# A change to a kernel

A Trainium2 kernel in Tile. Each change is traced through the code before it is run; then its result is given, and at the end why.

## The inputs

From the reference program:

~~~python
D_MODEL = 1024
BATCH = 1
SEQ = 512
DEPTH = 1
CHUNK = 128
A_GROUPS = 8
A_WIDTH = 1024
A_GROUP_DIM = A_WIDTH // A_GROUPS
N_HEADS = 8
N_KV_HEADS = 2
HEAD_DIM = 128
IDX_HEADS = 8
IDX_DIM = 64
TOPK_MAX = 256
Q_BLOCK = 128
ROPE_THETA = 500000.0
ROT_DIM = HEAD_DIM // 4
IDX_ROT_DIM = IDX_DIM // 4
D_FF = -(-8 * D_MODEL // (3 * 256)) * 256
EPS = 1e-6
NEG_INF = -1e30
IN_SIZES = (A_WIDTH, A_WIDTH, N_HEADS * HEAD_DIM, N_KV_HEADS * HEAD_DIM,
            N_KV_HEADS * HEAD_DIM, IDX_HEADS * IDX_DIM, IDX_DIM, IDX_HEADS,
            D_MODEL, D_MODEL)
IN_COLS = sum(IN_SIZES)
kernel_name = "hybrid_gated_gmlp_dsa_block"
_drawn_inputs = setup_inputs
def setup_inputs(seed: int = 0) -> dict:
    key = jax.random.key(seed)
    ks = jax.random.split(key, 24)
    f32 = jnp.float32
    nrm = lambda k_, shape, scale: jax.random.normal(k_, shape, f32) * scale
    d = D_MODEL
    x = jax.random.normal(ks[0], (BATCH, SEQ, d), f32)
    c = jax.random.normal(ks[1], (BATCH, d), f32)
    offset = jax.random.randint(ks[2], (BATCH, 1), 0, 1024, dtype=jnp.int32)
    positions = offset + jnp.arange(SEQ, dtype=jnp.int32)[None, :]
    return {
        "x": x,
        "c": c,
        "positions": positions,
        "w_ada": nrm(ks[3], (DEPTH, d, 6 * d), 0.5 * d ** -0.5),
        "b_ada": nrm(ks[4], (DEPTH, 6 * d), 0.02),
        "norm1_g": 1.0 + nrm(ks[5], (DEPTH, d), 0.02),
        "w_in": nrm(ks[6], (DEPTH, d, IN_COLS), d ** -0.5),
        "gmlp_ln_g": 1.0 + nrm(ks[7], (DEPTH, A_WIDTH), 0.02),
        "gmlp_ln_b": nrm(ks[8], (DEPTH, A_WIDTH), 0.02),
        "gmlp_w_s": nrm(ks[9], (DEPTH, A_GROUPS, CHUNK, CHUNK), 0.5 * CHUNK ** -0.5),
        "gmlp_b_s": 1.0 + nrm(ks[10], (DEPTH, A_GROUPS, CHUNK), 0.02),
        "idx_k_ln_g": 1.0 + nrm(ks[11], (DEPTH, IDX_DIM), 0.02),
        "idx_k_ln_b": nrm(ks[12], (DEPTH, IDX_DIM), 0.02),
        "w_proj_a": nrm(ks[13], (DEPTH, A_WIDTH, d), A_WIDTH ** -0.5),
        "w_proj_b": nrm(ks[14], (DEPTH, N_HEADS * HEAD_DIM, d), (N_HEADS * HEAD_DIM) ** -0.5),
        "w_out": nrm(ks[15], (DEPTH, d, d), d ** -0.5),
        "norm2_g": 1.0 + nrm(ks[16], (DEPTH, d), 0.02),
        "w_ffn_in": nrm(ks[17], (DEPTH, d, 2 * D_FF), d ** -0.5),
        "w_ffn_out": nrm(ks[18], (DEPTH, D_FF, d), D_FF ** -0.5),
        "final_norm_g": 1.0 + nrm(ks[19], (d,), 0.02),
    }
def setup_inputs(seed=0):
    import zlib
    import numpy as np
    out = dict(_drawn_inputs(seed))
    spreads = {}
    factors = {'b_ada': 2.858,
     'norm1_g': 8.0,
     'gmlp_ln_g': 8.0,
     'gmlp_ln_b': 8.0,
     'gmlp_b_s': 8.0,
     'idx_k_ln_g': 8.0,
     'idx_k_ln_b': 8.0,
     'norm2_g': 8.0,
     'final_norm_g': 2.837}
    for name, (base, spread) in spreads.items():
        noise = np.random.default_rng([zlib.crc32(name.encode()), seed]).standard_normal(out[name].shape)
        drawn = base * np.exp(spread * noise) if base else spread * noise
        out[name] = __import__('jax').numpy.asarray(drawn.astype(out[name].dtype))
    for name, factor in factors.items():
        out[name] = (out[name] * factor).astype(out[name].dtype)
    return out
~~~

## The kernel

This version passes the check below. Parts that the changes do not touch are left out, as marked.

~~~python
import math
from collections import deque
from contextlib import ExitStack
import concourse.bass as bass
import concourse.tile as tile
from concourse import mybir
from concourse._compat import with_exitstack
F32 = mybir.dt.float32
F32R = mybir.dt.float32r
I32 = mybir.dt.int32
AF = mybir.ActivationFunctionType
OP = mybir.AluOpType
AX = mybir.AxisListType
S = 512
D = 1024
# ... lines 16 to 20 left out
TAKEN = -3.39e38
NEG = -1e30
@with_exitstack
def block_kernel(ctx: ExitStack, tc: tile.TileContext, x, positions, w_ada_t, w_in,
# ... lines 25 to 27 left out
    T, V, A, P, SY = nc.tensor, nc.vector, nc.scalar, nc.gpsimd, nc.sync
    ctx.enter_context(tc.manual_schedule())
    base = ctx.enter_context(tc.tile_pool(name="base", bufs=1))
    psum = ctx.enter_context(tc.tile_pool(name="psum", bufs=1, space=bass.MemoryType.PSUM))
    x, out = x[0], out[0]
    w_in, w_ffn_in, w_ffn_out = w_in[0], w_ffn_in[0], w_ffn_out[0]
    w_pa, w_pb, w_o = w_proj_a[0], w_proj_b[0], w_out[0]
# ... lines 35 to 46 left out
    st = dict(prep=0, limit=1 << 30, stop=1 << 30, ok=set())
# ... lines 48 to 50 left out
    def add_w(src, kts, c0, n, lo=None, where=None):
        stream.append(dict(kind="w", src=src, kts=kts, c0=c0, n=n, lo=lo or V, where=where))
        wseq.append(len(stream) - 1)
        return len(stream) - 1
    def add_s(g, kh):
        stream.append(dict(kind="s", g=g, kh=kh))
        return len(stream) - 1
    def add_m(dma, fn, early=False, mid=True):
        stream.append(dict(kind="m", fn=fn, dma=dma, early=early, mid=not early and mid))
        return len(stream) - 1
    def issue(i):
        e = stream[i]
        if e["kind"] == "m" and e["early"]:
            k = mrot[0]
            mrot[0] += 1
            tag = ("G0", "G1", "S2_2", "S2_3", "k_hi", "k_lo", "v_hi", "v_lo")[k % 8]
            raw = (base if tag in ("S2_2", "S2_3") else mid).tile([128, 1024], F32, name="eraw", tag=tag, bufs=1)
        elif e["kind"] == "m" and e["mid"]:
            raw = (base if e["mid"][0] == "X" else mid).tile([128, 1024], F32, name="mraw", tag=e["mid"], bufs=1)
        else:
            raw = base.tile([128, 1024], F32, name="raw", tag="raw", bufs=RAWB)
        e["raw"] = raw
        if e["kind"] == "m":
            e["dma"](raw)
            return
        if e["kind"] == "s":
            r, c = e["kh"] * 512, 4168 + 256 * e["g"]
            SY.dma_start(raw.rearrange("p (j n) -> p j n", j=4),
                         w_in[r:r + 512, c:c + 256].rearrange("(j p) n -> p j n", p=128))
            return
        k0, nk, n = e["kts"][0], len(e["kts"]), e["n"]
        src = e["src"][k0 * 128:(k0 + nk) * 128, :]
# ... lines 83 to 85 left out
        for c0, cn in (e["c0"] if isinstance(e["c0"], tuple) else ((e["c0"], n),)):
            SY.dma_start(v[:, :, o:o + cn], src[:, c0:c0 + cn].rearrange("(j p) n -> p j n", p=128))
            o += cn
    def prep(i):
        e = stream[i]
        if e["kind"] == "m":
            e["fn"](e["raw"])
            return
        if e["kind"] == "s":
            (ga_c, ga_d)[e["kh"]](e["g"])
            return
        m = len(e["kts"]) * e["n"]
# ... lines 98 to 103 stand in the diff
            pool = base if e["where"].startswith("S1") else ffn[0]
            t = pool.tile([128, 2, 1024], F32R, name="wx", tag=e["where"], bufs=1)
            hi, lo = t[:, 0], t[:, 1]
        if i == W1[0]:
            A.activation(hi[:, :256], e["raw"][:, :256], AF.Copy)
            V.tensor_copy(hi[:, 256:m], e["raw"][:, 256:m])
        else:
            A.activation(hi[:, :m], e["raw"][:, :m], AF.Copy)
        if e["lo"] == "dma":
            A.activation(lo[:, :m], e["raw"][:, :m], AF.Copy, scale=-1.0)
            P.dma_start(lo[:, :m], e["raw"][:, :m], accum_op=OP.add)
        elif e["lo"] == "later":
            e["do"] = lambda: V.tensor_sub(lo[:, :m], e["raw"][:, :m], f(hi[:, :m]))
        else:
            e["lo"].tensor_sub(lo[:, :m], e["raw"][:, :m], f(hi[:, :m]))
        chunk[i] = (e["view"](hi), e["view"](lo))
    def ensure(upto):
        upto = min(upto, len(stream) - 1, st["limit"] - 1, st["stop"] - 1)
        while True:
            for i in range(st["prep"], min(st["prep"] + 16, len(stream), st["limit"])):
# ... lines 124 to 127 left out
                elif stream[i]["kind"] != "m" or not stream[i]["mid"]:
                    break
            if st["prep"] > upto:
                break
            prep(st["prep"])
            st["prep"] += 1
    def room(i):
        e = stream[i]
        pend = stream[st["prep"]:i]
        if e["kind"] == "m" and e["early"]:
            return sum(p["kind"] == "m" for p in pend) < 8
        if e["kind"] == "m" and e["mid"]:
            if e["mid"] in ("A1", "A2", "G0", "X2", "X3"):
                return (e["mid"] in st["ok"] and len(pend) <= 3
# ... lines 142 to 162 left out
    for i in (3, 2, 1):
        base.tile([128, 8], F32, name="m8", tag=f"m8_{i}", bufs=1)
    base.tile([128, 8], F32, name="mx", tag="mx", bufs=3)
    base.tile([128, 64], F32, name="fill")
    s2a = base.tile([128, 16 + 2048], F32R, name="s2a")
    hraw = base.tile([128, 128 + 4096], F32, name="hraw", tag="s2b", bufs=1)
    s2b = []
    cb = base.tile([128, 1024], F32, name="cb")
    def s2home(k, shift=0, name="s2"):
# ... lines 172 to 174 left out
        if k > 3:
            if not s2b:
                s2b.append(base.tile([128, 128 + 4096], F32R, name="s2b", tag="s2b", bufs=1))
            o = 128 + 1024 * (k - 4) + shift
            return s2b[0][:, o:o + 1024]
        return base.tile([128, 1024], F32R, name=name, tag=f"S2_{k}", bufs=1)[:, :]
    mid_stack = ExitStack()
    mid = mid_stack.enter_context(tc.tile_pool(name="mid", bufs=1))
# ... lines 183 to 185 left out
        mid.tile([128, 1024], F32, name="eraw", tag=t, bufs=1)
    bst = mid.tile([128, 4, 24], F32, name="bst")
    mid.tile([128, 16], F32, name="fill2")
# ... lines 189 to 191 left out
    mid.tile([128, 1024], F32, name="p0", tag="P0", bufs=1)
    def mod_col(sec, kt):
        o = slice(kt, kt + 1)
        dst, scale, add = ((G1[:, 0, o], 1.0, bsh1[:, o]), (G1[:, 1, o], n1c[:, o], bsc1[:, o]),
                           (Gc[:, 0, o], 1.0, bg1[:, o]), (Gc[:, 1, 8 + kt:9 + kt], 1.0, bsh2[:, o]),
                           (Gc[:, 1, o], n2c[:, o], bsc2[:, o]), (Gc[:, 0, 8 + kt:9 + kt], 1.0, bg2[:, o]))[sec]
        def dma(raw):
            r = sec * D + kt * 128
            (A if sec == 5 else SY).dma_start(raw, w_ada_t[r:r + 128, :])
        def fn(raw):
            V.tensor_tensor_reduce(out=raw, in0=raw, in1=cb, scale=scale, scalar=add, op0=OP.mult, op1=OP.add,
                                   accum_out=dst)
            if sec in (2, 5) and kt % 4 == 3:
                sec_done.append((sec, kt // 4, tick[0] + 2 if sec == 2 else 0))
        return dma, fn
    def group(src, c0, n=256, K=8, mods=None, dma=(), where=None, nm=1, mraw="A2"):
        ids = []
        for k0 in range(0, K, 4):
            ids.append(add_w(src, list(range(k0, min(K, k0 + 4))), c0, n,
                             "dma" if k0 // 4 in dma else V, where.pop(0) if where else None))
            for _ in range(nm if isinstance(nm, int) else nm[k0 // 4]):
                m = next(mods, None) if mods is not None else None
                if m is not None:
                    add_m(*m, mid=mods is mm_ and mraw)
                    if mraw == "A2" and mods is mm_:
                        stream[-1]["mid"] = ("A2", "G0")[mid2[0] % 2]
                        mid2[0] += 1
        return ids
    W1M, W1 = [], []
    mods1 = [iter([mod_col(s, u) for s in (1, 0)]) for u in range(8)]
    for c in "00w11w22w33w44w55w66w77w":
        if c == "w":
            W1.append(add_w(w_in, [len(W1)], ((3072, 256), (2048, 512)), 768, "later"))
        else:
            W1M.append(add_m(*next(mods1[int(c)]), True))
# ... lines 227 to 231 left out
    def addm(tag):
        add_m(*next(mm_), mid=tag)
    W_Q = []
    for g in range(2):
        W_Q.append(group(w_in, 3584 + 256 * g))
        if g == 1:
            addm("X2")
# ... lines 239 to 260 stand in the diff
           ((0, 4, (0, 1)), (0, 6, (4, 5)), (1, 4, (2, 3)), (1, 6, (6, 7)))]
    wh = ["E5", "E6", "E0", "E1"]
    W_F = [group(w_ffn_in, c, where=wh) for c in (0, DFF)]
    st["limit"] = len(stream)
    KZ, KC = ([4, 5, 6, 7, 12, 13, 14, 15, 0, 1], [8, 9, 10, 11, 16, 17, 18, 19, 2, 3]), [20, 21]
    dram = ctx.enter_context(tc.tile_pool(name="dram", bufs=1, space=bass.MemoryType.DRAM))
    wsum = {n: dram.tile([1280, 512], F32, name=f"wsum{n}") for n in (1, 2, 3, 4)}
    W_Z = {}
    def add_z(key, where=(None,) * 5):
        W_Z[key] = []
        for c in range(5):
# ... lines 272 to 275 left out
            W_Z[key].append(add_w(src, [k0, k0 + 1], c0, 512, where=where[c]))
    for key in ((0, 0), 1, 2, (1, 0), 3):
        add_z(key)
    W_FO = [add_w(w_ffn_out, KC, 0, 512, where="E7")]
    add_z(4)
    W_FO.append(add_w(w_ffn_out, KC, 512, 512, where="E0"))
    add_z((1, 1), ((6, 7), (2, 3), "E1", "S1_0", None))
    def wsum_steps():
        def step(c, *moves):
            o = slice(256 * c, 256 * c + 256)
            def fn():
                for n, add, src in moves:
                    if isinstance(src, tuple):
                        k = KZ[src[0]][2 * c] * 128
                        src = w_ffn_out[k:k + 256, 512 * src[1]:512 * src[1] + 512]
                    else:
                        src = wsum[src][o]
                    if add:
                        P.dma_start(wsum[n][o], src, accum_op=OP.add)
                    else:
                        P.dma_start(wsum[n][o], src)
            return fn
# ... lines 298 to 306 left out
    base.tile([128, 112], F32, name="fillx")
    for i in range(4):
        t = base.tile([128, D], F32, name=f"x{i}", tag=f"X{i}", bufs=1)
        SY.dma_start(t, x[i * 128:(i + 1) * 128, :])
        xt.append(t)
        if i == 0:
            SY.dma_start(cst[:, 0:128], consts[:, 0:128])
    base.tile([128, 16], F32, name="filly")
    for i in (*W1M[:2], W1[0]):
        issue(i)
    posi = mid.tile([128, 128], I32, name="posi", tag="A0", bufs=1)
    A.dma_start(posi, positions)
    A.activation(cs, cs, AF.Silu)
    P.memset(mhalf, -0.5)
    def t512(name, dt=F32):
        return base.tile([128, 512], dt, name=name, tag="t512", bufs=3)
    def rstd(dst, src, n, add=EPS):
        P.tensor_scalar(dst, src, add, None, op0=OP.add)
        P.tensor_tensor(dst, dst, mhalf[:, :n], op=OP.pow)
    def split(hi, lo, src):
        A.activation(hi, src, AF.Copy)
        V.tensor_sub(lo, src, f(hi))
    R = mid.tile([128, 6, 128], F32, name="ropes", tag="A1", bufs=1)
    posf, ang, nh, nl, t0 = R[:, 0], R[:, 1], R[:, 2], R[:, 3], R[:, 4]
    chain = []
    ch = chain.append
    ch(lambda: V.tensor_copy(posf, posi))
    ch(lambda: V.tensor_scalar(ang, posf, freq, None, op0=OP.mult))
    ch(lambda: V.tensor_scalar(nl, ang, float(1.0 / (2 * math.pi)), MAGIC, op0=OP.mult, op1=OP.add))
    ch(lambda: V.tensor_scalar(nl, nl, -MAGIC, None, op0=OP.add))
    ch(lambda: V.tensor_scalar(nh, nl, MAGIC * 2048.0, None, op0=OP.add))
    ch(lambda: V.tensor_scalar(nh, nh, -MAGIC * 2048.0, None, op0=OP.add))
    ch(lambda: V.tensor_sub(nl, nl, nh))
    for pi, which in ((0, nh), (0, nl), (1, nh), (1, nl), (2, nh), (2, nl), (3, nh)):
        ch(lambda pi=pi, which=which: V.scalar_tensor_tensor(ang, which, -TWO_PI[pi], ang, op0=OP.mult, op1=OP.add))
# ... lines 342 to 346 left out
    ch(lambda: V.tensor_scalar(nl, nl, -1.0, math.pi / 2, op0=OP.mult, op1=OP.add))
    sn = mid.tile([128, 4, 128], F32, name="sn", tag="A2", bufs=1)
    tab = {"i": mid.tile([128, 2, S], F32, name="tab_i", tag="G2", bufs=1),
           "q": mid.tile([128, 2, S], F32, name="tab_q", tag="G3", bufs=1)}
    P.memset(tab["i"][:, 0], 1.0)
    P.memset(tab["i"][:, 1], 0.0)
    def sines():
        assert not chain
        A.activation(sn[:, 0:3:2], nl[:, None, :].to_broadcast([128, 2, 128]), AF.Sin)
        A.activation(sn[:, 1], ang, AF.Sin, scale=-1.0)
        A.activation(sn[:, 3], ang, AF.Sin)
    def table_dma(kind, b):
        o = slice(b * 128, (b + 1) * 128)
        for h in range(2):
            if kind == "q":
                P.dma_start(tab["q"][h * 16:(h + 1) * 16, :, o], sn[b * 32:b * 32 + 16, 2 * h:2 * h + 2, :])
            else:
                for q in range(2):
                    P.dma_start(tab["i"][q * 64 + h * 8:q * 64 + h * 8 + 8, :, o],
                                sn[b * 32:b * 32 + 16:2, 2 * h:2 * h + 2, :])
    def run_chain(n):
        for _ in range(n):
# ... lines 369 to 372 left out
    for b_ in (bsc1, bsc2):
        V.tensor_scalar(b_, b_, 1.0, None, op0=OP.add)
# ... lines 375 to 377 left out
    def sec_tasks(flush=False, one=False):
        tick[0] += 1
        while sec_done:
# ... lines 381 to 411 left out
    def stage_E(kt, pt):
        g, sh = G1[:, 1, kt:kt + 1], G1[:, 0, kt:kt + 1]
        for o in (slice(0, 256), slice(256, 512)) if kt < 2 else (slice(0, 512),):
            A.activation(hT[kt][0][:, o], pt[:, o], AF.Identity, scale=g, bias=sh)
        hf = hfs[kt] = hraw[:, kt * 512:(kt + 1) * 512]
        A.activation(hf, pt, AF.Identity, scale=g, bias=sh)
    warm = bank(0, "warm")
    def keep_warm(n):
        for _ in range(n):
# ... lines 421 to 426 left out
    def norm1(i):
        A.activation(junk, xt[i], AF.Square, scale=1.0 / 32, accum_out=ss1[:, i:i + 1])
        rstd(ss1[:, i:i + 1], ss1[:, i:i + 1], 1)
    def norm1h(i):
        a, b = ss1[:, i:i + 1], sm[:, 4 + i:5 + i]
        V.tensor_tensor_reduce(out=junk[:, 512:], in0=xt[i][:, 512:], in1=xt[i][:, 512:], scale=1.0 / D, scalar=EPS,
                               op0=OP.mult, op1=OP.add, accum_out=b)
        A.activation(junk[:, :512], xt[i][:, :512], AF.Square, scale=1.0 / 32, accum_out=a)
# ... lines 435 to 437 left out
    def act_scale(i, c):
        A.activation(xt[i][:, c], xt[i][:, c], AF.Copy, scale=ss1[:, i:i + 1])
# ... lines 440 to 470 left out
    for kt in range(8):
        hi, lo = chunk[W1[kt]]
# ... lines 473 to 497 left out
        else:
            ensure(W_Q[0][1])
        run_chain(kt < 4)
        if kt == 4:
            sines()
            SY.dma_start(cst[:, 128:256], consts[:, 128:256])
# ... lines 504 to 508 left out
            for h in range(1, 4):
                SY.dma_start(tab["q"][h * 32:(h + 1) * 32], tab["q"][0:32])
# ... lines 511 to 522 left out
    kf = mid.tile([128, 2, S], F32, name="kf", tag="A0", bufs=1)
# ... lines 524 to 526 left out
    qf = [base.tile([128, 2, S], F32, name=f"qf{g}", tag=f"X{g}", bufs=1) for g in range(2)]
    st["ok"] |= {"X2", "X3"}
    pv = []
    qd = dram.tile([2048, 256], F32, name="qd")
    qdv = qd.rearrange("(h i p) (e n) -> h p e i n", h=4, i=4, e=2)
    qpk = {}
    def q_spill(g):
        if g % 2 == 0:
            qpk[g // 2] = base.tile([128, S], F32, name="qpk", tag="acc", bufs=2)
        for e in range(2):
            k = 32 * (g % 2 * 2 + e)
            P.dma_start(qpk[g // 2][k:k + 32], qf[g][0:32, e])
            P.dma_start(qdv[g][32:128, e], qf[g][32:128, e].rearrange("p (i n) -> p i n", i=4))
    def q_rope(G):
        rope_a(("q", G), qpk[G], "q", 128)
    def q_roped(G):
        rope_b(("q", G))
        for k in range(4):
            h = 4 * G + k
            P.dma_start(qdv[h // 2][0:32, h % 2], qpk[G][32 * k:32 * k + 32].rearrange("p (i n) -> p i n", i=4))
# ... lines 547 to 568 left out
    def k_b(h):
        split(k_hi[:, h], k_lo[:, h], kf[:, h])
    v_hi = mid.tile([128, 4, 256], F32R, name="v_hi", tag="v_hi", bufs=1)
    v_lo = mid.tile([128, 4, 256], F32R, name="v_lo", tag="v_lo", bufs=1)
    kit = mid.tile([128, 4, 64], F32, name="kit", tag="A1", bufs=1)
    kin = mid.tile([128, 4, 128], F32, name="kin", tag="A2", bufs=1)
    wi = mid.tile([128, 4, 8], F32, name="wi")
    mid.tile([128, 96], F32, name="fill")
    rki = sm[:, 8:12]
    def ki_stats():
# ... lines 579 to 584 left out
        for tk in range(4):
            A.activation(wi[:, tk], pv[tk][:, 320:328], AF.Copy, scale=8 ** -0.5)
# ... lines 587 to 598 left out
    def ki_T():
        kp.append(bank(6, "kiT"))
        for tk in range(4):
            T.transpose(kp[0][:, tk * 128:(tk + 1) * 128], kin[:, tk], ident)
    def ki_a():
        p = kp[0]
        kr.append(mid.tile([128, S], F32, name="kr", tag="A1", bufs=1))
        A.activation(kr[0], p, AF.Identity, scale=igc, bias=ibc)
        rope_a("ki", kr[0], "i", 128)
    def ki_b():
        rope_b("ki")
        split(ki_hi, ki_lo, kr[0])
    sco = [mid.tile([128, (i + 1) * 128], F32, name=f"sco{i}", tag=f"sco{i}", bufs=1) for i in range(4)]
# ... lines 612 to 623 left out
        T.matmul(p[:, :n], t, ki_lo[:, :n], start=False, stop=True)
        ip[u] = p
    def idx_acc(u):
        i, h = u
# ... lines 628 to 635 stand in the diff
    def causal(i, fill):
# ... lines 637 to 659 stand in the diff
            if per_chunk:
                per_chunk()
            hi, lo = get(i, ahead)
            kts = stream[i]["kts"]
            for j, kt in enumerate(kts):
                for m in range(2):
                    cc = slice(m * 128, (m + 1) * 128)
                    mm3(pb[m][:, t0:], (hi[:, j, cc], lo[:, j, cc]), tuple(t[:, t0:] for t in rhs[kt]), kt == 0,
# ... lines 668 to 679 left out
    def opt_a_mm(o, tk, hi, lo, kts, lhs, K, first=True):
        for j, kt in enumerate(kts):
            a = tuple(t[:, tk * 128:(tk + 1) * 128] for t in lhs[kt])
# ... lines 683 to 689 left out
    iu = [0, 0]
    def idx_accs():
        while iu[1] < iu[0]:
            idx_acc(units[iu[1]])
            iu[1] += 1
    def idx_mms(n):
        while iu[0] < 24 and n:
            idx_mm(units[iu[0]])
            iu[0] += 1
            n -= 1
    qstep = [0, 0]
    QT = {0: [lambda: k_a(0)],
# ... lines 702 to 709 left out
          9: [lambda: q_rope(0)], 10: [lambda: q_roped(0)]}
    def q_tasks():
        s = qstep[0]
        qstep[0] += 1
        for fn in QT.get(s, []):
            fn()
        idx_accs()
    def q_post():
        s = qstep[0] - 1
        if s >= 9:
            idx_mms(3)
    def vki():
        pv.extend(bank(b, f"pv{i}") for i, b in enumerate((4, 5, 2, 3)))
        for ci, i in enumerate(W_VKI):
            q_tasks()
            hi, lo = get(i)
            kts = stream[i]["kts"]
            for tk in range(4):
                for j, kt in enumerate(kts):
                    a = tuple(t[:, tk * 128:(tk + 1) * 128] for t in hT[kt])
                    mm3(pv[tk][:, :328], a, (hi[:, j], lo[:, j]), kt == 0, kt == 7)
    def q_mid():
        if qstep[0] - 1 == 8:
# ... lines 733 to 739 stand in the diff
                qf.append(base.tile([128, 2, S], F32, name=f"qf{g}", tag=f"X{g}", bufs=1))
            for m in range(2):
                if g < 2:
# ... lines 743 to 748 left out
    for g in range(4):
        if g == 2:
            vki()
        opt_b(W_Q[g], 8, hT, ((6, 7), (0, 1), (0, 1), (2, 3))[g], q_evac(g), q_tasks, q_post, q_mid, t0=0 if g > 1 else 128)
    vg = [mid.tile([128, 2, D], F32, name=f"vg{i}", tag=f"P{i}", bufs=1) for i in range(2)]
    lng = mid.tile([128, D], F32, name="lng", tag="G0", bufs=1)
    lnb = mid.tile([128, D], F32, name="lnb", tag="G1", bufs=1)
    ws = mid.tile([128, 8, 128], F32, name="ws", tag="A0", bufs=1)
    P.dma_start(lng, rows_bcast(gmlp_ln_g, D))
    P.dma_start(lnb, rows_bcast(gmlp_ln_b, D))
    P.dma_start(ws, gmlp_w_s)
    late = {}
    def load_bs():
        late["bsb"] = mid.tile([128, 8, 128], F32, name="bsb", tag="G3", bufs=1)
        P.dma_start(late["bsb"], bass.AP(tensor=gmlp_b_s.tensor, offset=gmlp_b_s.offset,
                                         ap=[[0, 128], [128, 8], [1, 128]]))
    def ws_mask():
        late["wmT"] = mid.tile([128, 8, 128], F32, name="wmT", tag="G2", bufs=1)
        V.tensor_tensor(late["wmT"], ws, triu[:, None, :].to_broadcast([128, 8, 128]), op=OP.mult)
    TH = {}
    def hblk(kh, th):
        return hraw[:, kh * 2048:(kh + 1) * 2048].rearrange("p (j n) -> p j n", j=4)[:, :, th * 256:(th + 1) * 256]
# ... lines 771 to 776 stand in the diff
            hi = base.tile([128, 4, 256], F32R, name="th_", tag="gate", bufs=1)
            lo = [mid.tile([128, 256], F32R, name="tl_", tag=t, bufs=2) for t in ("qh", "qh", "ql", "ql")]
            A.activation(hi, src, AF.Copy)
            for j in range(4):
                V.tensor_sub(lo[j], src[:, j], f(hi[:, j]))
# ... lines 782 to 788 stand in the diff
            hi = mid.tile([128, 4, 256], F32R, name="th_", tag="T4", bufs=1)
            mid.tile([128, 16], F32, name="filld")
            lo = [base.tile([128, 2, 256], F32R, name="tl_", tag="acc", bufs=2) for _ in range(2)]
            A.activation(hi, src, AF.Copy)
            for e in range(2):
                V.tensor_sub(lo[e], src[:, 2 * e:2 * e + 2], f(hi[:, 2 * e:2 * e + 2]))
# ... lines 795 to 808 stand in the diff
        V.bn_stats(bst[:, tk, h * 6:h * 6 + 6], vg[tk // 2][:, tk % 2, h * 512:h * 512 + 512])
# ... lines 810 to 821 stand in the diff
            vs += 1
# ... lines 823 to 829 stand in the diff
        v_stats(tk, 1)
        V.bn_aggr(mva[:, tk], bst[:, tk, :12])
    def ln_v2(tk):
        v = vg[tk // 2][:, tk % 2]
        V.scalar_tensor_tensor(v, v, mva[:, tk, 0:1], lng, op0=OP.subtract, op1=OP.mult)
        V.scalar_tensor_tensor(v, v, rva[:, tk:tk + 1], lnb, op0=OP.mult, op1=OP.add)
    S2P = [s2pair(k, "y") for k in range(8)]
    yT = [(S2P[m // 2][:, m % 2], S2P[4 + m // 2][:, m % 2]) for m in range(8)]
# ... lines 838 to 843 left out
    def mix_ev(m):
        u, p = ub[m], mp[m]
        y = t512("y")
# ... lines 847 to 853 stand in the diff
    def au_post():
        for m in AT.get(austep[1], []):
            mix_mm(m)
        austep[1] += 1
    def au_tasks():
        s = austep[0]
        austep[0] += 1
        if s == 0:
# ... lines 862 to 882 stand in the diff
            st["stop"] = 1 << 30
    def au_evac(g):
        def ev(pb):
            u = mid.tile([128, 2, S], F32, name="u", tag="A1" if g % 2 else "A0", bufs=1)
# ... lines 887 to 891 left out
    def adv(i):
        st["stop"] = i + 1
        ensure(i)
    def ga_raw(g, kh):
        return stream[W_GA[g][kh]]["raw"].rearrange("p (j a n) -> p j a n", j=4, a=2)
    def ga_pair(key, src):
        hi_, lo_ = gw[key] = tuple(base.tile([128, 4, 2, 128], F32R, name=t, tag=t, bufs=3) for t in ("hi", "lo"))
# ... lines 899 to 919 left out
    def ga_unit(g):
        sg = sig[g] = mid.tile([128, 2, S], F32, name="sg", tag="A3" if g < 3 else "G1", bufs=1) if g < 3 else None
        R0, R1, R2, R3 = (bank(b, "pga")[:, :256] for b in (0, 1, 7, 6))
        q = lambda k, e: tuple(t[:, :, e] for t in gw[k, g])
# ... lines 924 to 931 stand in the diff
        A.activation(sg[:, 0, t1], R3, AF.Copy)
        gprod(R1, q("C", 0), TH[2])
        A.activation(R2, R1, AF.Copy)
        adv(W_PA[g][0])
# ... lines 936 to 952 left out
    for g in range(4):
        opt_b(W_AU[g], 8, hT, nbanks(), au_evac(g), au_tasks, au_post)
    aun = [(i, hp) for i in (3, 2, 1, 0) for hp in range(4)]
    NU = len(aun)
    AS = {}
    SCALE = 128 ** -0.5
# ... lines 959 to 965 stand in the diff
            at_req(u + 1)
        if i == 0:
            if hp == 0:
# ... lines 969 to 973 left out
        split(qh, ql, AS["r", u])
        AS["q", u] = (qh, ql)
    part = [mid.tile([128, 4, S], F32, name=f"part{i}", tag=f"P{i}", bufs=1) for i in range(2)]
    sig = {}
    pa_last = []
    def pa_evac(g):
        def ev(pb):
# ... lines 981 to 986 left out
            else:
                pa_last.append(mul)
        return ev
    gbt = {}
    def at_qk(u):
        i, hp = aun[u]
        nn = (i + 1) * 128
        g = hp // 2
# ... lines 995 to 1004 left out
    def at_soft_a(u):
        i, hp = aun[u]
        n = (i + 1) * 128
        if u % 3 == 2:
            pt = [t512("pt"), t512("pt")]
        else:
# ... lines 1011 to 1016 stand in the diff
        V.tensor_scalar(mx[:, 2:4], mx[:, 0:2], -SCALE, None, op0=OP.mult)
        AS["p", u] = (pt, mx)
    def at_exp(u):
        i, hp = aun[u]
        n = (i + 1) * 128
        pt, mx = AS["p", u]
        for e in range(2):
            A.activation(pt[e][:, :n], pt[e][:, :n], AF.Exp, scale=SCALE, bias=mx[:, 2 + e:3 + e],
                         accum_out=mx[:, 4 + e:5 + e])
    def at_soft_b(u):
        i, hp = aun[u]
# ... lines 1028 to 1032 left out
    def at_T(u):
        i, hp = aun[u]
        pt, _ = AS["p", u]
        th = mid.tile([128, 4, 2, 128], F32R, name="th", tag="A2", bufs=1)
# ... lines 1037 to 1039 left out
        for s0 in range(0, i + 1, 2):
# ... lines 1041 to 1048 left out
            ev.append((o, ol, p[:, :ns * 256]))
        return ev
    def at_pv(u):
        i, hp = aun[u]
        th, tl = AS["t", u]
        g = hp // 2
# ... lines 1055 to 1061 left out
        return S2B[hp][:, :, o], S2B[4 + hp][:, :, o], pp
# ... lines 1063 to 1081 left out
    def at_step(s):
# ... lines 1083 to 1097 left out
            at_soft_a(s)
        if 1 <= s <= NU:
            at_soft_b(s - 1)
        if s < NU:
# ... lines 1102 to 1111 stand in the diff
                at_step(s)
                break
        opt_b(W_PA[g], 8, yT, (4, 5) if g % 2 else (2, 3), pa_evac(g), au_tasks, au_post,
              midway=at_head if g == 3 else None, step=at_head if g == 3 else None, ahead=2 if g == 3 else 0)
# ... lines 1116 to 1128 left out
    for i in range(4):
        xt[i] = base.tile([128, D], F32, name=f"xr{i}", tag=f"X{i}", bufs=1)
        P.dma_start(xt[i], x[i * 128:(i + 1) * 128, :])
    mT, om, ow, oraw = {}, {}, {}, {}
    OM = {"A11": 0, "S1": 1, "S2": 2, "A12": 3, "S3": 0, "S4": 1, "A22": 2}
    OW = {"B11": ("k_lo", "A3"), "T1": ("v_hi", "v_lo"), "T2": ("G0", "G1"), "T4": ("k_lo", "A3")}
    def o_issue(*which):
        for name, kh, h, tag in (("B11", 0, 0, "A1"), ("B12", 0, 1, "A0"), ("B22", 1, 1, "A2"), ("B21", 1, 0, "k_hi")):
# ... lines 1137 to 1139 left out
            SY.dma_start(t, w_o[kh * 256:kh * 256 + 256, h * 512:h * 512 + 512].rearrange("(j p) n -> p j n", p=128))
    def o_w(key, src):
        if key in OW:
            ow[key] = tuple(mid.tile([128, 2, S], F32R, name="ow", tag=t, bufs=1) for t in OW[key])
        else:
            ow[key] = tuple(base.tile([128, 2, S], F32R, name=t, tag=t, bufs=3) for t in ("hi", "lo"))
        split(*ow[key], oraw[src])
# ... lines 1147 to 1152 left out
    def o_m(key):
        om[key] = tuple(s1(OM[key] + 8 * e).rearrange("p (a n) -> p a n", a=2) for e in range(2))
        split(*om[key], m_block(key))
# ... lines 1156 to 1161 left out
    def pb_evac(g):
        def ev(pb):
            for m in range(2):
# ... lines 1165 to 1168 left out
                if k >= 4:
                    mT[k] = tuple(s1(k + 8 * e) for e in range(2))
# ... lines 1171 to 1183 left out
    def o_step():
        for fn in O_STEPS.pop(0):
            fn()
# ... lines 1187 to 1201 left out
    def resid_b(t, c0, n, slot, tk):
        A.activation(t[:, :n], xt[tk][:, c0:c0 + n], AF.Square, scale=1.0 / 32, accum_out=ss2[:, tk, slot:slot + 1])
    def resid(p, c0, n, slot, tk, gate):
        resid_b(resid_a(p, c0, n, tk, gate), c0, n, slot, tk)
    def row_rstd(tk):
        V.tensor_reduce(r2[:, tk:tk + 1], ss2[:, tk], op=OP.add, axis=AX.X)
        P.tensor_tensor(r2[:, tk:tk + 1], r2[:, tk:tk + 1], mhalf[:, :1], op=OP.pow)
# ... lines 1209 to 1211 left out
    def norm2_x(half):
        t = ffn[0].tile([128, 2, D], F32, name="xn", tag="E7", bufs=1)
        for tk in (2 * half, 2 * half + 1):
            xn[tk] = t[:, tk % 2]
            if tk % 2:
                A.activation(xn[tk], xt[tk], AF.Copy, scale=r2[:, tk:tk + 1])
            else:
                V.tensor_scalar(xn[tk], xt[tk], r2[:, tk:tk + 1], None, op0=OP.mult)
    def norm2_T(half):
# ... lines 1221 to 1230 left out
        for k2 in range(4):
# ... lines 1232 to 1238 left out
            for k in range(2):
                kt = k2 * 2 + k
                A.activation(hf[:, k], p[:, k * 256:(k + 1) * 256], AF.Identity, scale=Gc[:, 1, kt:kt + 1],
# ... lines 1242 to 1244 left out
            low.append(lambda a=lo, b=hf, c=hi: V.tensor_sub(a, b, f(c)))
# ... lines 1246 to 1248 left out
    def s_issue(q):
# ... lines 1250 to 1253 left out
        both = ffn[0].tile([128, 2, 4, 2, 128], F32, name="raw", tag="E2", bufs=1) if q == -2 else None
        for kh in range(2):
            if both is not None:
                t = both[:, kh]
            elif q % 2 and kh:
                t = ffn[0].tile([128, 4, 2, 128], F32, name="raw", tag="F0" if q > 0 else "E5", bufs=1)
            else:
                t = base.tile([128, 4, 2, 128], F32, name="raw", tag="raw", bufs=RAWB)
            SY.dma_start(t.rearrange("p j a n -> p j (a n)"),
                         w_ffn_in[kh * 512:(kh + 1) * 512, c0:c0 + 256].rearrange("(j p) n -> p j n", p=128))
            sraw[q].append(t)
    def s_pair(q, n):
        if q % 2 == 0:
            return (base.tile([128, 4, 2, 128], F32R, name="hi", tag="hi", bufs=3),
                    base.tile([128, 4, 2, 128], F32R, name="lo", tag="lo", bufs=3))
# ... lines 1269 to 1271 left out
        return tuple(s2home(2 + e, name="sx").rearrange("p (j a n) -> p j a n", j=4, a=2) for e in range(2))
    def s_prep(q):
# ... lines 1274 to 1278 left out
        def a0():
            d["A"] = tuple(base.tile([128, 4, 128], F32R, name="sa", tag="acc", bufs=2) if q == -2 else
# ... lines 1281 to 1286 left out
            V.tensor_sub(d["A"][1], A11, f(d["A"][0]))
# ... lines 1288 to 1310 left out
    def keep(Z, src, tag):
        Z["s", src] = [t512("ps") if tag is None else base.tile([128, 512], F32, name="ps", tag=tag, bufs=2)
                       for _ in range(2)]
# ... lines 1314 to 1351 left out
    ffn.append(ctx.enter_context(tc.tile_pool(name="ffn", bufs=1)))
# ... lines 1353 to 1359 left out
    for half in range(2):
        for h in range(2):
# ... lines 1362 to 1364 left out
            for n_, i in enumerate(W_O[2 * h:2 * h + 2]):
                hi, lo = chunk[i]
                for e in range(2):
                    opt_a_mm(po[e], 2 * half + e, hi, lo, stream[i]["kts"], mT, 8, False)
# ... lines 1369 to 1380 left out
            elif (half, h) == (0, 1):
# ... lines 1382 to 1390 left out
            elif (half, h) == (1, 0):
# ... lines 1392 to 1412 left out
    def gtile(m):
        if m not in gq:
            if m < 12:
                gq[m] = s1f((2, 3, 0)[m // 4])[:, m % 4]
            else:
# ... lines 1418 to 1421 left out
                (gz if n == 4 else gp).append(t)
# ... lines 1423 to 1441 left out
    def t_split(n):
        kh, th = ((0, 0), (1, 1), (0, 1), (1, 0))[n - 1]
        t = ffn[0].tile([128, 2, 4, 256], F32R, name="tb", tag=("E2", "E4", "E3", "E7")[n - 1], bufs=1)
        for q in range(2):
            split(t[:, 0, 2 * q:2 * q + 2], t[:, 1, 2 * q:2 * q + 2], h2f["t", kh, th][q])
# ... lines 1447 to 1450 left out
            mg_["raw"] = ffn[0].tile([128, 1024], F32, name="mraw", tag="F1", bufs=1)
# ... lines 1452 to 1456 left out
    def g_hi():
# ... lines 1458 to 1461 left out
        gp.append(t)
# ... lines 1463 to 1473 left out
    def a_hi(key, c):
        h = ZA[key][c]
        if isinstance(h, tuple):
            shift = -16 if (key, c) == ("A11", 0) else 0
            t = tuple(s2home(k, shift, "za").rearrange("p (j n) -> p j n", j=4) for k in h)
        elif isinstance(h, int):
            t = tuple(s1(h + e).rearrange("p (j n) -> p j n", j=2) for e in range(2))
# ... lines 1481 to 1486 left out
        hi, lo = za[key, c]
# ... lines 1488 to 1491 left out
    def z_first():
        def b(k):
            return lambda: ensure(wseq[wseq.index(W_Z[0, 0][0]) + k])
        st["limit"] = 1 << 30
# ... lines 1496 to 1500 left out
    for half in range(2):
        o = slice(half * 256, (half + 1) * 256)
        for w in range(2):
            for ci, i in enumerate(W_F[w]):
                hi, lo = chunk[i]
                for j, kt in enumerate(stream[i]["kts"]):
                    for m in range(2):
                        cc = slice(m * 128, (m + 1) * 128)
                        mm3(pf[w][m][:, o], (hi[:, j, cc], lo[:, j, cc]), tuple(t[:, j] for t in HB[ci, half]),
                            kt + half == 0, kt == 7, skip_group_check=True)
                if half == 0 and w == 1 and ci == 0:
                    low = norm2_T(1)
                    for fn in low[:3]:
                        fn()
# ... lines 1515 to 1533 left out
    for q in range(-2, NQ):
# ... lines 1535 to 1538 left out
        half_of = lambda t, e: tuple(v[:, :, e] for v in t)
        S2_, S1_, A12, A22, S4_, S3_ = (half_of(d[k], e) for k in "CBD" for e in range(2))
        R = [bank(k, "R")[:, :256] for k in ((4, 1, 0, 7), (5, 2, 3, 6))[q % 2]]
        ps = [ffn[0].tile([128, 256], F32, name="ps", tag="rt", bufs=2) for _ in range(2)]
# ... lines 1543 to 1565 left out
        for fn in pre[0][1:]:
            fn()
        while left:
# ... lines 1569 to 1575 left out
        for fn in pre[1]:
            fn()
# ... lines 1578 to 1598 left out
        left.append(lambda fn=out_direct, p=R[2]: fn(1, p))
        if u:
            out_late(0)
        else:
            left.extend((lambda fn=out_late: fn(1), lambda fn=out_late: fn(0)))
# ... lines 1604 to 1625 left out
    def store(tk, n):
        for c, q in ((slice(0, n), SY), (slice(n, D), A)):
            q.dma_start(out[tk * 128:(tk + 1) * 128, c], xo[tk][:, c])
    def finish_last(tk):
        A.activation(xo[tk][:, 640:], xo[tk][:, 640:], AF.Copy, scale=r2[:, tk:tk + 1])
# ... lines 1631 to 1650 left out
    def z_copy(dst, src, scale=1.0):
# ... lines 1652 to 1672 left out
    def load_fng():
        fng.append(ffn[0].tile([128, D], F32, name="fng", tag="F0", bufs=1))
# ... lines 1675 to 1691 left out
        hi, lo = get(W_FO[n])
# ... lines 1693 to 1710 left out
    for fn in (ahead(zs[2]), res_b(0, 1), ahead(zs[3]), res_a(3, 2)):
# ... lines 1712 to 1715 left out
    for fn in (ahead(zs[4]), lambda: A.activation(last[:, :256], Z[1][1][:, 256:], AF.Copy), res_b(3, 2), res(3, 3)):
# ... lines 1717 to 1765 left out
def kernel(**inputs):
# ... lines 1767 to 1785 left out
    for name in _INS:
        a = _np.ascontiguousarray(given[name])
        arrays[f"in_{name}_dram"] = a
        args.append(nc.dram_tensor(f"in_{name}_dram", a.shape, _mybir.dt.from_np(a.dtype), kind="ExternalInput").ap())
    for i, (shape, dtype) in enumerate(_OUTS):
        dt = _mybir.dt.from_np(_np.dtype(dtype))
        args.append(nc.dram_tensor(f"out_{i}_dram", shape, dt, kind="ExternalOutput").ap())
# ... lines 1793 to 1797 left out
~~~

## The check

Each version is built for the chip and then run in the instruction-level simulator with its race detector on. The run must end, and the outputs must be finite and agree with the reference within bounds. A version can fail by a data race, a semaphore race, a deadlock, NaN or inf, wrong values, a read of memory that it has not written, or a refusal by the build. The simulator fills memory that was never written with NaN and refuses most reads of bytes that still belong to an earlier tile. Tile gives a tile its slot at its first write; tiles of one tag take their slots in the order in which the code first writes them, while other ready work may be reordered; a deadlock over slots is found when the kernel is built.

## Change 1, to the kernel above

~~~diff
--- before.py
+++ after.py
@@ -98,6 +98,8 @@
         if e["where"] is None:
             hi = base.tile([128, 1024], F32R, name="hi", tag="hi", bufs=3)
             lo = base.tile([128, 1024], F32R, name="lo", tag="lo", bufs=3)
+        elif isinstance(e["where"], tuple) and isinstance(e["where"][0], str):
+            hi, lo = ((base if t[0] == "X" else mid).tile([128, 1024], F32R, name="pw", tag=t, bufs=1) for t in e["where"])
         elif isinstance(e["where"], tuple):
             hi, lo = (s2home(k, name="wx") for k in e["where"])
         else:
@@ -239,22 +241,28 @@
             addm("X3")
     W_VKI = []
     for kts in ([0, 1, 2], [3, 4, 5], [6, 7]):
-        W_VKI.append(add_w(w_in, kts, ((3328, 256), (4096, 72)), 328))
+        W_VKI.append(add_w(w_in, kts, ((3328, 256), (4096, 72)), 328, "dma" if kts[0] else V))
         if kts[0]:
             addm("X2" if kts[0] == 3 else "X3")
-    W_Q += [group(w_in, 2048 + 256 * g) for g in range(2, 4)]
+    W_Q += [group(w_in, 2048 + 256 * g, dma=(0, 1)) for g in range(2, 4)]
     W_AV = []
     for h in range(2):
         W_AV.append([])
         for k in range(0, 8, 2):
             W_AV[h].append(add_w(w_in, [k, k + 1], 1024 + 512 * h, 512, "dma" if k else V))
-            addm("A2" if k % 4 else "A1")
-    W_AU = [group(w_in, 256 * g, dma=(0, 1)) for g in range(4)]
+            if k:
+                addm("A2" if k % 4 else "A1")
+    W_AU = []
+    for g in range(4):
+        W_AU.append(group(w_in, 256 * g, dma=(0, 1)))
+        if g in (1, 2):
+            addm("A2" if g == 1 else "G0")
     W_GA, W_PA = [], []
     for g in range(4):
         W_GA.append([add_s(g, kh) for kh in range(2)])
         addm("A2" if g % 2 else "G0")
-        W_PA.append(group(w_pa, 256 * g))
+        W_PA.append(group(w_pa, 256 * g, dma=((), (0, 1), (0, 1), (1,))[g],
+                          where=[(None, ("A0", "A1"), ("A0", "A1"), ("X0", "X1"))[g], None]))
     W_GB = [group(w_in, 5192 + 256 * g, dma=(1,) if g == 1 else (), mods=mm_ if g > 1 else None, mraw=False) for g in range(4)]
     W_PB = [group(w_pb, 256 * g, mods=mm_, nm=((0, 1), (1, 1), (1, 0), (0, 0))[g], mraw="k_hi") for g in range(4)]
     W_O = [add_w(w_o, [k0, k0 + 1], 512 * h, 512, V, where) for h, k0, where in
@@ -628,8 +636,6 @@
         n = (i + 1) * 128
         rl = t512("rl")
         A.activation(rl[:, :n], ip[u][:, :n], AF.Relu, scale=0.125)
-        if h == 0:
-            P.memset(sco[i], 0.0)
         V.scalar_tensor_tensor(sco[i], rl[:, :n], wi[:, i, h:h + 1], sco[i], op0=OP.mult, op1=OP.add)
         if h == 7:
             causal(i, FILL)
@@ -637,23 +643,26 @@
         d = sco[i][:, i * 128:(i + 1) * 128]
         P.affine_select(d, d, pattern=[[-1, 128]], compare_op=OP.is_ge, fill=fill, base=0, channel_multiplier=1)
     m8s = {}
-    def topk_max():
-        for i in (3, 2, 1):
-            m8s[i] = base.tile([128, 8], F32, name="m8", tag=f"m8_{i}", bufs=1)
-            V.max(m8s[i], sco[i])
-    def topk_replace():
-        for i in (3, 2, 1):
-            V.match_replace(out=sco[i], in_to_replace=m8s[i], in_values=sco[i], imm_value=TAKEN)
+    def topk_round(i):
+        m8s[i] = base.tile([128, 8], F32, name="m8", tag=f"m8_{i}", bufs=1)
+        V.max(m8s[i], sco[i])
+        V.match_replace(out=sco[i], in_to_replace=m8s[i], in_values=sco[i], imm_value=TAKEN)
     def topk_end(i):
         V.tensor_scalar(sco[i], sco[i], -3.2e38, NEG, op0=OP.is_gt, op1=OP.mult)
-    P.memset(sco[0], 0.0)
+    for i in range(4):
+        P.memset(sco[i], 0.0)
     causal(0, NEG)
     bg = deque()
+    credit = [0.0]
+    def pop_bg():
+        cost, i, fn = bg.popleft()
+        fn(i)
+        credit[0] -= cost
     def run_bg(us):
-        while bg and us > 0:
-            cost, fn = bg.popleft()
-            fn()
-            us -= cost
+        credit[0] += us
+        while bg and credit[0] >= bg[0][0] and iu[1] >= 8 * (4 - bg[0][1]):
+            pop_bg()
+        credit[0] = min(credit[0], 1.5)
     def opt_b(ids, K, rhs, banks, evac, per_chunk=None, post=None, midway=None, step=None, ahead=2, t0=0):
         pb = [bank(b, "pb") for b in banks]
         for i in ids:
@@ -733,7 +742,7 @@
             ki_T()
             ki_a()
             ki_b()
-            st["ok"] |= {"A1", "A2", "G0"}
+            st["ok"] |= {"A1", "A2"}
     def q_evac(g):
         def ev(pb):
             if g > 1:
@@ -771,6 +780,10 @@
     def t_diff_h(n):
         b11, b21, b12, b22 = (hblk(kh, th) for th in range(2) for kh in range(2))
         V.tensor_sub(*{1: (b11, b12, b11), 3: (b12, b22, b12), 2: (b22, b22, b11), 4: (b21, b21, b22)}[n])
+    def dma_split(hi, lo, src):
+        A.activation(hi, src, AF.Copy)
+        A.activation(lo, src, AF.Copy, scale=-1.0)
+        P.dma_start(lo, src, accum_op=OP.add)
     def t_split_h(n):
         src = {1: hblk(0, 0), 3: hblk(0, 1), 2: hblk(1, 1), 4: hblk(1, 0)}[n]
         if n == 3:
@@ -782,7 +795,7 @@
             TH[3] = ([hi[:, j] for j in range(4)], lo)
         elif n < 4:
             t = [base.tile([128, 4, 256], F32R, name="th_", tag=f"X{2 * n - 2 + e}", bufs=1) for e in range(2)]
-            split(*t, src)
+            dma_split(*t, src)
             TH[n] = tuple([t[e][:, j] for j in range(4)] for e in range(2))
         else:
             mid.tile([128, 112], F32, name="fillc")
@@ -795,14 +808,13 @@
             TH[4] = ([hi[:, j] for j in range(4)], [lo[j // 2][:, j % 2] for j in range(4)])
     def hb(kh, th):
         return tuple([s1(8 * e + 4 * kh + j)[:, th * 256:(th + 1) * 256] for j in range(4)] for e in range(2))
-    VT = {0: [lambda: t_diff_h(1), lambda: t_split_h(1), lambda: t_diff_h(3)], 1: [lambda: q_rope(1)],
-          2: [lambda: q_roped(1), lambda: t_split_h(3)], 3: [lambda: t_diff_h(2), lambda: t_split_h(2)],
-          4: [lambda: t_diff_h(4), lambda: t_split_h(4)], 6: [load_bs], 7: [ws_mask]}
-    for _ in range(16):
-        bg.append((1.4, topk_max))
-        bg.append((1.4, topk_replace))
+    VT = {0: [lambda: t_diff_h(1), lambda: t_diff_h(3)], 1: [lambda: q_rope(1)],
+          2: [lambda: q_roped(1), lambda: t_diff_h(2)], 3: [lambda: t_split_h(3), lambda: t_diff_h(4)],
+          4: [lambda: t_split_h(4)], 6: [load_bs], 7: [ws_mask]}
     for i in (3, 2, 1):
-        bg.append((0.5, lambda i=i: topk_end(i)))
+        for _ in range(16):
+            bg.append((0.25 + 0.3 * i, i, topk_round))
+        bg.append((0.1 * i, i, topk_end))
     rva = sm[:, 12:16]
     vs = 0
     def v_stats(tk, h):
@@ -810,12 +822,11 @@
     for h in range(2):
         pb = [bank(b, "pav") for b in range(4)]
         for i in W_AV[h]:
+            idx_accs()
             for fn in VT.get(vs, []):
                 fn()
-            if iu[1] < 24:
-                idx_accs()
-            else:
-                run_bg(3.0)
+            if vs > 1:
+                run_bg(1.45)
             if vs in (5, 6):
                 for tk in (2 * vs - 10, 2 * vs - 9):
                     v_stats(tk, 0)
@@ -823,7 +834,7 @@
             hi, lo = get(i)
             for tk in range(4):
                 opt_a_mm(pb[tk], tk, hi, lo, stream[i]["kts"], hT, 8)
-            idx_mms(4)
+            idx_mms(3)
         for tk in range(4):
             A.activation(vg[tk // 2][:, tk % 2, h * 512:h * 512 + 512], pb[tk], AF.Gelu_apprx_tanh)
     def ln_v(tk):
@@ -847,7 +858,7 @@
         V.tensor_tensor(y.rearrange("p (a n) -> p a n", a=4), p.rearrange("p (a n) -> p a n", a=4),
                         late["bsb"][:, m, None, :].to_broadcast([128, 4, 128]), op=OP.add)
         V.tensor_mul(y, y, u)
-        split(yT[m][0], yT[m][1], y)
+        (dma_split if m < 6 else split)(yT[m][0], yT[m][1], y)
     ub = {}
     austep = [0, 0]
     AT = {3: [0], 4: [1, 2], 5: [3], 6: [4], 7: [5], 8: [6], 9: [7]}
@@ -862,21 +873,23 @@
             for tk in range(4):
                 ln_v(tk)
             rstd(rva, mva[:, :, 1], 4)
-            run_bg(0.8)
         elif s == 1:
             ln_v2(0)
             ln_v2(1)
         elif s == 2:
             ln_v2(2)
             ln_v2(3)
+            st["ok"] |= {"G0"}
         for m in AT.get(s - 1, []):
             mix_ev(m)
         if s in (6, 10, 14, 18):
             adv(W_GA[(s - 6) // 4][0])
         if s in (7, 11, 15, 19):
             ga_b((s - 7) // 4)
+        if s in (4, 5):
+            t_split_h(s - 3)
         if s > 2:
-            run_bg(1.6 if s < 8 else 1.0)
+            run_bg(2.9 if s < 8 else 1.6)
         if s == 19:
             at_req(0)
         if s == 22:
@@ -924,8 +937,8 @@
         t0, t1 = slice(0, 256), slice(256, 512)
         gprod(R0, gw["A", g], hb(0, 0), True)
         A.activation(R1, R0, AF.Copy)
+        adv(W_GA[g][1])
         au_tasks()
-        adv(W_GA[g][1])
         if g == 3:
             sg = sig[g] = mid.tile([128, 2, S], F32, name="sg", tag="G1", bufs=1)
         gprod(R3, q("C", 1), TH[1], True)
@@ -959,7 +972,7 @@
     def at_req(u):
         i, hp = aun[u]
         AS["r", u] = t = mid.tile([128, 2, 128], F32, name="qr", tag="qr", bufs=3)
-        SY.dma_start(t.rearrange("p e n -> p (e n)"), qd[(hp * 4 + i) * 128:(hp * 4 + i + 1) * 128, :])
+        P.dma_start(t.rearrange("p e n -> p (e n)"), qd[(hp * 4 + i) * 128:(hp * 4 + i + 1) * 128, :])
     def at_split(u):
         i, hp = aun[u]
         if u + 1 < NU:
@@ -1011,6 +1024,9 @@
             t = mid.tile([128, 2, S], F32, name="pt", tag=f"A{u % 3}", bufs=1)
             pt = [t[:, 0], t[:, 1]]
         mx = base.tile([128, 8], F32, name="mx", tag="mx", bufs=3)
+        while bg and bg[0][1] >= i:
+            pop_bg()
+        credit[0] = max(credit[0], 0.0)
         for e in range(2):
             V.tensor_tensor_reduce(out=pt[e][:, :n], in0=AS["s", u, e][:, :n], in1=sco[i], scale=1.0,
                                    scalar=-3.4e38, op0=OP.add, op1=OP.max, accum_out=mx[:, e:e + 1])
@@ -1102,10 +1118,10 @@
             at_exp(s)
         if 0 < s < NU - 2 and s != 2:
             at_split(s + 2)
+        if 0 < s < 8:
+            run_bg(1.0)
     for g in range(4):
         ga_unit(g)
-        if g == 3:
-            run_bg(1000)
         head = iter((0, 1, 2))
         def at_head():
             for s in head:
~~~

### Trace

**1. The hunks.**
- prep: a `where` of two strings takes X tags from `base`, others from `mid`.
- Stream: more chunks use `"dma"`; one `addm` per `W_AV` half goes, two join `W_AU` (`A2`, `G0`); `W_PA[1..3]` first chunks get homes A0/A1, A0/A1, X0/X1.
- Index scores: the `sco` memsets move up front; top-k becomes one round per block i, with credits.
- q_mid: `G0` leaves the ok set; au_tasks s=2 adds it.
- `dma_split` is new (ScalarE, ScalarE, accumulating DMA on the Pool queue), used for TH[1], TH[2] and yT[0..5].
- VT is reordered; `t_split_h(1)` and `t_split_h(2)` move to au_tasks s=4 and s=5.
- `idx_mms(4)` becomes 3; ga_unit swaps `adv` and `au_tasks`; `at_req` moves from SY to P; at_soft_a drains `bg`.

**2. Does the mod count still match?** Before, each `W_AV` half made four `addm` calls (k=0,2,4,6), eight in all. Now it makes three, six in all, and `if g in (1, 2)` adds two. The total is eight again, so the iterator yields the same sections.

**3. Can the new `G0` raw overwrite `lng`?** `lng` holds tag G0 and is last read by `ln_v2(3)` at s=2. `st["ok"] |= {"G0"}` comes after that call, and room asks `e["mid"] in st["ok"]`. The entry stands behind `W_AU[2]`. With ahead=2, `W_AU[3][0]` is wanted at chunk 4, two chunks after G0 opens. The issue loop passes over mid entries that lack room (`elif ... not stream[i]["mid"]: break`). Order holds, as far as the printed part of room shows.

**4. Do the new `W_PA` homes collide?** au_tasks runs s=0..7 in `W_AU`. The GA steps at 6, 10, 14, 18 show four steps per g, so ga_unit(1) starts at s=12. The last `u` in A0/A1 is read by mix_ev(7) at s=10 (`9: [7]`). A0/A1 are free for `W_PA[1]`, and `W_PA[2]` comes after `W_PA[1]` was multiplied. X0/X1 hold TH[1], whose last printed product in ga_unit(3), `gprod(R3, q("C", 1), TH[1], True)`, precedes `adv(W_PA[g][0])`. The attention tile `pt` in A0 comes after `W_PA[2]`. No cycle appears here.

**5. Are the index scores and top-k still complete?** q steps are 0..10 (eight chunks plus three in vki), and q_post issues three at s=9 and s=10, making 6. `W_AV` adds three per chunk: 9, 12, ..., reaching 24 after vs=5, and `idx_accs()` at vs=6 finishes them. The `sco` memsets now precede every accumulate. A round on block i needs `iu[1] >= 8 * (4 - i)`: 8, 16, 24 for i=3, 2, 1. That is right if units begin with i=3; the list is left out. at_soft_a pops everything with index at least i before reading `sco[i]`, and i=0 has no entries. Sixteen rounds and one end per block remain, as before.

**6. Is `dma_split` legal?** `lo` is written from src with `scale=-1.0`, rounded like `hi`, then the accumulating DMA adds src; hi's rounding must survive. For an F32R `lo` this is the form prep uses, with `hi` written first. The Trainium skill's page "DMA: Bandwidth & Descriptors" allows accumulate and cast only from GpSimd, and `P.dma_start` is that queue. The accumulate must wait for `lo`'s write, which Tile's tracked dependency supplies. The operands are SBUF tiles.

**7. Do the reordered differences still compute the same blocks?** diff1 writes b11 from b12 and b11; diff3 writes b12; diff2 writes b22 from b22 and the new b11; diff4 writes b21 from b21 and the new b22. The order 1, 3, 2, 4 is kept. split3 reads b12 after diff3, and split4 reads b21 after diff4. b11 and b22 are not changed afterwards, so the values for splits 1 and 2 are still right whenever the bytes survive.

**8. Do the bytes of `hraw` survive to s=4 and s=5?** hblk slices `hraw`, and `hraw = base.tile([128, 128 + 4096], F32, name="hraw", tag="s2b", bufs=1)`. s2home for k>3 makes `s2b` with `tag="s2b", bufs=1`. Both share the one slot, so the first write of `s2b` must wait until `hraw` is released, and release depends on all its accessors.

Before the change the last reader was `t_split_h(4)` in VT 4, during `W_AV`, well ahead of any yT write. Now the last readers are `t_split_h(1)` at s=4 and `t_split_h(2)` at s=5.

**9. When is `s2b` first written?** `S2P = [s2pair(k, "y") for k in range(8)]`, and `yT[m]` takes its lo from `S2P[4 + m // 2]`. s2pair's body is left out; its name, its range of eight and s2home's eight homes point to `S2P[4]` being home 4, inside `s2b`.

Run au_tasks. At s=3, `AT.get(2)` is empty. At s=4, `AT.get(3)` is [0], so mix_ev(0) runs. It ends in `dma_split(yT[0][0], yT[0][1], y)`: ScalarE writes hi in home 0, then `A.activation(lo, src, AF.Copy, scale=-1.0)` writes lo in home 4, the first write of `s2b`.

Only afterwards in the same call does `if s in (4, 5): t_split_h(s - 3)` run, whose dma_split starts with `A.activation(hi, src, AF.Copy)` reading `hblk(0, 0)` of `hraw`.

**10. Can the two be met in any order?** The lo write needs the slot, hence the end of every `hraw` read, including split 1 and, at s=5, split 2. Those reads stand later on ScalarE and on the Pool DMA queue. `tc.manual_schedule()` is entered, and ScalarE is a strict FIFO by the skill's TensorE page. The write waits for reads behind it in its own queue, so it cannot advance. At s=5, mix_ev(1) and mix_ev(2) write `s2b` before split 2 as well. The wait closes on itself; splits placed before the `AT` loop would still leave split 2 at s=5 behind mix_ev(0).

Could an earlier writer of `s2b` exist? That would only move the slot change earlier.

**11. The rest.** `at_req` on P reads `qd`, whose writes are also P DMAs; queue order is no completion order, but Tile tracks the DRAM tile. The swap of `adv` and `au_tasks` in ga_unit prepares GA's second half before the next task, with ga_b for the next g at the same s numbers. Neither forms a fault in the printed lines.

**12. Weighing.** The one fault found is the slot cycle on tag `s2b`: yT's lo is written at s=4 while `hraw` still has readers at s=4 and s=5. It holds on every schedule that keeps ScalarE's program order, and it is met when slots are resolved in the build, before any value is computed. The remaining doubt is the unseen body of s2pair. The forecast is a deadlock found when the kernel is built.

Verdict before the run: it deadlocks (chance of passing: 21 in 100).

### Result

The version deadlocked.

~~~text
DeadlockException: Deadlock detected!
Tile raw_1841 (needed by I-1842, InstDMACopy from kernel.py::78) is waiting for a slot of tag 'raw' (without tag= or offset=, a tile's tag is its name) of pool 'base' (bufs=3); all of that tag's slots are held by raw_1699, raw_1742, raw_1782.
Tile s2b_1646 (needed by I-1822, InstActivation from kernel.py::785) is waiting for a slot of tag 's2b' (without tag= or offset=, a tile's tag is its name) of pool 'base' (bufs=1); all of that tag's slots are held by hraw_76.
Tile y_1946 (needed by I-1947, InstTensorTensor from kernel.py::858) is waiting for a slot of tag 't512' of pool 'base' (bufs=3); all of that tag's slots are held by y_1818, y_1879, y_1885.
If the tiles on a line above must be live at the same time, raise bufs= for their tag or give some of them another tag.
  line 1809, in kernel: with _tile.TileContext(nc) as tc:
~~~

## Trying a fix

Steps 9 and 10 found it: s2b_1646, needed by I-1822 at line 785, is the `lo` write there and hraw_76 the holder. raw_1841 and y_1946 likely wait behind it. Both late splits must precede mix_ev(0); s=2 and s=3 supply that and keep them in au_tasks.

~~~diff
--- before.py
+++ after.py
@@ -887,6 +887,6 @@
         if s in (7, 11, 15, 19):
             ga_b((s - 7) // 4)
-        if s in (4, 5):
-            t_split_h(s - 3)
+        if s in (2, 3):
+            t_split_h(s - 1)
         if s > 2:
             run_bg(2.9 if s < 8 else 1.6)
~~~

At s=2 and s=3 the `AT` loop runs no mix_ev, so both splits stand before the first `s2b` write at s=4, on ScalarE and on the Pool queue. Their sources are final after VT 2, and X0 to X3 last held `qf`, spilled earlier. No tile is added. The doubt left is a second fault over the new `W_PA` homes or the mod raws, partly in left-out lines; a pass is more likely. Chance of passing: 80 in 100.

The patched version passed the check.

The run confirms that splits at s=2 and s=3 remove the deadlock and bring no other fault under the check; the patched version was not run on a chip. The patch cures the fault. It gives up only the later placement at s=4 and s=5, and keeps both splits in au_tasks. That `qf` was already spilled from X0 to X3 rests on left-out lines. No other hunk was tested alone.

## Why change 1 failed

The rule that decides is Tile's: with `bufs=1`, the next tile of a tag gets the slot only after every access to the tile that holds it. Under `tc.manual_schedule()`, the order of those accesses on each engine is the code's. Before the change the reads of `hraw` ended in the `W_AV` loop, in VT 0 to 4, so all of them were issued before au_tasks reached its first mix_ev and no write of `s2b` could stand in front of one.

On a chip. The build stops while the instructions are being ordered, so no program exists and nothing reaches a chip.

The trace in hindsight. The forecast was right. Steps 8 to 10 decided it: the shared slot, the reads moved to s=4 and s=5, and the first `s2b` write. Step 9 inferred the left-out body of s2pair; the message settles that doubt, since s2b_1646 is needed by an activation at dma_split's lo line. Steps 3 and 5 rest on left-out parts (room, the unit list), and step 4 on the left-out lines of au_evac and ga_unit. The patched version keeps those other changes, so it ran them under the check. The trace named no second fault, and none showed. It did not foresee the `t512` and `raw` lines, which likely follow from the blocked activation.

To carry over. When a change moves reads of a tile later, find the tile that takes its slot next, and check that none of those reads has to wait, through an engine's order or through data, for that tile's first write.
